# A change to a kernel

A Trainium2 kernel in raw Bass. Each change is traced through the code before it is run; then its result is given, and at the end why.

## The inputs

From the reference program:

~~~python
D_MODEL = 1024
BATCH = 1
SEQ = 512
DEPTH = 2
CHUNK = 64
N_MIXERS = 2
N_MLSTM = (DEPTH + 1) // 2
N_RGLRU = DEPTH // 2
ML_HEADS = 8
ML_QK_DIM = D_MODEL // 2 // ML_HEADS
ML_V_DIM = D_MODEL // ML_HEADS
ML_QK = ML_HEADS * ML_QK_DIM
ML_V = ML_HEADS * ML_V_DIM
ML_IN = 2 * ML_QK + 2 * ML_V + 2 * ML_HEADS
GATE_CAP = 15.0
ML_M_INIT = -1e30
LRU_WIDTH = D_MODEL
LRU_BLOCKS = 4
LRU_BLOCK = LRU_WIDTH // LRU_BLOCKS
CONV_WIDTH = 4
LRU_C = 8.0
_FF_RAW = -(-8 * D_MODEL // 3)
D_FF = -(-_FF_RAW // 256) * 256
EPS = 1e-6
kernel_name = "hybrid_mlstm_rglru_trunk"
~~~

The reference program's inputs, by name, type and shape:

~~~text
x: float32 [1, 512, 1024]
ml_w_in: float32 [1, 1024, 3088]
ml_b_if: float32 [1, 16]
ml_head_norm: float32 [1, 1024]
ml_w_out: float32 [1, 1024, 1024]
lru_w_in: float32 [1, 1024, 2048]
lru_conv_w: float32 [1, 4, 1024]
lru_conv_b: float32 [1, 1024]
lru_w_gate_a: float32 [1, 4, 256, 256]
lru_b_gate_a: float32 [1, 1024]
lru_w_gate_x: float32 [1, 4, 256, 256]
lru_b_gate_x: float32 [1, 1024]
lru_lambda: float32 [1, 1024]
lru_w_out: float32 [1, 1024, 1024]
norm_pre_mix: float32 [2, 1024]
norm_post_mix: float32 [2, 1024]
norm_pre_ffn: float32 [2, 1024]
norm_post_ffn: float32 [2, 1024]
ffn_w_gate: float32 [2, 1024, 2816]
ffn_w_up: float32 [2, 1024, 2816]
ffn_w_down: float32 [2, 2816, 1024]
~~~

## The kernel

This version passes the check below. Parts that the changes do not touch are left out, as marked.

~~~python
from contextlib import ExitStack
import numpy as np
import concourse.bass as bass
import concourse.mybir as mybir
F32 = mybir.dt.float32
F32R = mybir.dt.float32r
ALU = mybir.AluOpType
ACT = mybir.ActivationFunctionType
P = 128
D = 1024
S = 512
KT = D // P
TT = S // P
HALF = S // 2
HEADS = 8
DK = 64
DV = 128
# ... lines 18 to 21 left out
CONV = 4
FF = 2816
FT = FF // P
# ... lines 25 to 31 left out
N_UP0 = 16
N_DOWN0 = N_UP0 + 2 * FP
N_U = N_DOWN0 + 2 * KT
N_GB0 = N_U + 4
N_GA, N_GX = N_GB0 + 1, N_GB0 + 2
N_GB1 = N_GX + 1
N_RGOUT = N_GB1 + 3
N_UP1 = N_RGOUT + 4
N_DOWN1 = N_UP1 + 2 * FP
N_END = N_DOWN1 + 2 * KT
V_PREMIX, V_POSTMIX, V_PREFFN, V_POSTFFN, V_HEAD, V_CONVW, V_CONVB, V_LAM, V_BA = (
    0, 16, 32, 48, 64, 72, 104, 112, 120)
ITEMS_OUT = [(0, 0, 1, 0, S), (1, 1, 1, 0, S), (2, 2, 1, 0, S), (3, 3, 1, 0, S),
             (0, 4, 2, 0, HALF), (1, 6, 2, 0, HALF), (2, 4, 2, HALF, HALF), (3, 6, 2, HALF, HALF)]
ITEMS_DOWN = [(m % 2, m, 1, 0, S) for m in range(7)] + [(1, 7, 1, 0, HALF), (2, 7, 1, HALF, HALF)]
RESULT_BANKS = [(0, 3), (4, 6), (1, 2), (0, 3)]
def build(nc, a, out):
    ctx = ExitStack()
    with ctx:
        free = [-(-nc.sbuf_base // 64) * 64]
# ... lines 52 to 56 left out
        vt = sb("vt", [P, P])
# ... lines 58 to 65 left out
        xsh = sb("xsh", [P, KT, S], F32R)
        xsl = sb("xsl", [P, KT, S], F32R)
        y = sb("y", [P, KT, S])
        raw = [sb(f"raw{s}", [P, 2048]) for s in range(2)]
# ... lines 70 to 75 stand in the diff
        sil = sb("sil", [P, 2, S])
        prod = sb("prod", [P, 2, S])
        region = free[0]
        acth = sb("acth", [P, FT, S], F32R)
        actl = sb("actl", [P, FT, S], F32R)
        assert free[0] <= nc.sbuf_usable_end, (free[0], nc.sbuf_usable_end)
        end = free[0]
        free[0] = region
# ... lines 84 to 92 left out
        early = free[0]
        masked = [sb(f"masked{i}", [P, TT, P]) for i in range(2)]
        dec = sb("dec", [P, 1280])
        pt = [sb(f"pt{i}", [P, 1280]) for i in range(2)]
# ... lines 97 to 102 stand in the diff
        vrow2 = sb("vrow2", [KT, P])
        gw = sb("gw", [P, KT, 40])
        assert free[0] <= end
        free[0] = early
# ... lines 107 to 110 left out
        free[0] = region
        upad = sb("upad", [P, KT, CONV - 1 + S + 1])
        uc = sb("uc", [P, KT, S])
# ... lines 114 to 116 left out
        gel = sb("gel", [P, KT, S])
# ... lines 118 to 120 left out
        free[0] = at_uch
        la = sb("la", [P, KT, S])
        lt = sb("lt", [P, KT, S])
        free[0] = xs_at
        outT = sb("outT", [P, TT, D])
        bank = [ctx.enter_context(nc.psum_tensor(f"bank{i}", [P, 512], F32))[:, :] for i in range(8)]
        M = bank[:4]
        SUM = bank[4:6]
        ROW = bank[6:8]
        def sem(name):
            return ctx.enter_context(nc.semaphore(name))
# ... lines 132 to 138 left out
        w_used = sem("w_used")
        consts = sem("consts")
# ... lines 141 to 145 left out
        hx_a = sem("hx_a")
# ... lines 147 to 152 left out
        yroot = sem("yroot")
        ydiag = sem("ydiag")
        yrow = sem("yrow")
        yscaled = sem("yscaled")
        h_up = sem("h_up")
        h_sq = sem("h_sq")
        hsum = sem("hsum")
        hmean = sem("hmean")
        hroot = sem("hroot")
        hdiag = sem("hdiag")
        hrow = sem("hrow")
# ... lines 164 to 169 stand in the diff
        silu = sem("silu")
        prod_done = sem("prod_done")
        act_h = sem("act_h")
        act_l = sem("act_l")
# ... lines 174 to 194 left out
        yml_v = sem("yml_v")
        yml_p = sem("yml_p")
# ... lines 197 to 202 stand in the diff
        ul = sem("ul")
        gb_done = sem("gb_done")
        gb_out = sem("gb_out")
# ... lines 206 to 237 left out
        def item_ready(bd, i):
            n, base = first_block[bd], done_before[bd]
# ... lines 240 to 250 left out
        def u_ready(i):
            if i < 2:
                return u_done, i + 1
            if i < 4:
                return w_used, N_U + i - 1
            b = (i - 4) // 2
            return (u_done, 3 + b) if i % 2 == 0 else (w_used, N_U + 3 + b)
        def gb_ready(g, m):
            return (gb_done, g + 1) if m == 0 else (w_used, N_GB0 + 1 if g == 0 else N_GB1 + g)
        def ga_ready(m, g):
            return (ga_done, (KT - 1) * g + m + 1) if m < KT - 1 else (w_used, N_GA + g + 1)
        def gate_ready(layer, b, j, m):
            nu = (N_UP0, N_UP1)[layer]
            if m == 0:
                return (gate_done, up_done)[b], FP * layer + 1 + j
            return w_used, nu + 2 * j + b + 1
# ... lines 267 to 270 left out
        def _(sp):
            def load(n, src, c=BC, slot=None, wait=None, landed=None):
                s = n % 2 if slot is None else slot
                if wait is None:
                    wait = n - 1 if n >= 2 else None
# ... lines 276 to 332 left out
        def _(act):
            def hi(n, c=2048, slot=None, landed=None, used=None):
                s = n % 2 if slot is None else slot
                act.wait_ge(raw_in[s], 16 * (n // 2 + 1) if landed is None else landed)
                if used is None:
                    used = n - 1 if n >= 2 else None
                if used is not None:
                    act.wait_ge(w_used, used)
                act.activation(wh[s][:, 0:c], raw[s][:, 0:c], ACT.Copy).then_inc(hi_done, 1)
            def item(bd, i, bk, m0, nm, t0, nt, acc):
                act.wait_ge(*item_ready(bd, i))
                src = bank[bk][:, 0:nm * nt].rearrange("p (m t) -> p m t", m=nm)
# ... lines 345 to 348 left out
                act.activation(sqy[:, 0:nt] if nm == 1 else sq,
                               bank[bk][:, 0:nt] if nm == 1 else src, ACT.Square).then_inc(item_out, 1)
            def items(bd, which, lst):
# ... lines 352 to 364 stand in the diff
                    act.activation(xsh[:, k, q * HALF:(q + 1) * HALF], y[:, k, q * HALF:(q + 1) * HALF],
                                   ACT.Copy).then_inc(xh, 1)
# ... lines 367 to 384 stand in the diff
                bd = 2 * layer + 1
                with act.Fori(0, 3) as i:
                    for t in range(2):
                        hi(0, c, slot=0, landed=16 * ((nd + 2) // 2 + 1 + t) + 32 * i, used=nd + 1 + 2 * t + 4 * i)
# ... lines 389 to 391 left out
                hi(nd + 15, c)
                items(bd, [6], ITEMS_DOWN)
            def down_item(bd, i, t):
                act.wait_ge(w_used, first_block[bd] + 4 * i + 2 * t + 2)
# ... lines 396 to 412 stand in the diff
                               ACT.Square, accum_out=small[:, 16 + j:17 + j]).then_inc(xsum, 1)
            hi(0)
            for k in range(1, KT, 2):
                act.wait_ge(xT_done, k + 1)
                act.activation(h[:, k, :], bank[k][:, :], ACT.Copy).then_inc(hx_a, 1)
# ... lines 418 to 448 left out
            def square_nums(t):
# ... lines 450 to 452 left out
                for j in range(TT):
                    src = ROW[j // 2][:, (j % 2) * (DV + 1):(j % 2) * (DV + 1) + DV]
# ... lines 455 to 472 left out
            for t in range(HEADS):
                mix_hi(t)
                if t == HEADS - 3:
                    hi(13)
            items(0, [0, 1], ITEMS_OUT)
# ... lines 478 to 496 stand in the diff
            act.wait_ge(lam_v, 1)
# ... lines 498 to 524 stand in the diff
                act.activation(y[:, m, :], bank[2 + m % 2][:, :], ACT.Sigmoid,
                               bias=vt[:, V_BA + m:V_BA + m + 1]).then_inc(ga_out, 1)
            hi(N_GB1)
# ... lines 528 to 535 left out
            act.wait_ge(w_used, N_GX + 1)
            act.wait_ge(ga_out, 2 * KT)
            for m in range(KT):
                act.activation(la[:, m, :], y[:, m, :], ACT.Exp, scale=lamc[:, 4, m:m + 1])
                act.activation(lt[:, m, :], y[:, m, :], ACT.Tanh, scale=lamc[:, 5, m:m + 1]).then_inc(ab, 1)
            for m in range(0, KT, 4):
# ... lines 542 to 548 stand in the diff
                    hi(N_RGOUT)
            for m in range(KT):
                act.wait_ge(ry, m + 1)
                act.activation(xsh[:, m, :], lt[:, m, :], ACT.Copy).then_inc(ryh, 1)
            hi(N_RGOUT + 1)
            items(2, [0, 1], ITEMS_OUT)
# ... lines 555 to 561 stand in the diff
                act.wait_ge(oT, 2 * j + 2)
                act.activation(outT[:, j, 512:1024], bank[RESULT_BANKS[j][1]][:, :], ACT.Copy).then_inc(oc_a, 1)
        @block.gpsimd
        def _(pool):
            def root(dst, src, n, mean, mean_at, done):
                pool.wait_ge(mean, mean_at)
                pool.tensor_tensor(dst, src, expo[:, 0:n], ALU.pow).then_inc(done, 1)
            def ysq(bd, q):
                root(small[:, 4 + 2 * q:6 + 2 * q], small[:, 2 * q:2 * q + 2], 2, ymean, 2 * bd + q + 1, yroot)
# ... lines 571 to 582 left out
            def xs_lo(p, q):
                for k in range(1, KT, 2):
                    pool.wait_ge(xh, 16 * p + 8 * q + k + 1)
                    t = slice(q * HALF, (q + 1) * HALF)
                    pool.tensor_tensor(xsl[:, k, t], y[:, k, t], xsh[:, k, t].bitcast(F32),
                                       ALU.subtract).then_inc(xl_p, 1)
# ... lines 589 to 600 stand in the diff
            pool.memset(ones[:, :], 1.0).then_inc(consts, 1)
            pool.memset(expo[:, :], -0.5).then_inc(consts, 1)
            pool.memset(mask[:, :], 0.0).then_inc(consts, 1)
            pool.memset(sel[:, :, :], 0.0).then_inc(consts, 1)
            pool.memset(v[:, :, :, DV:DV + 1], 1.0).then_inc(consts, 1)
            pool.wait_ge(consts, 6)
# ... lines 607 to 642 left out
        def _(dve):
            def lo(n, c=2048, slot=None, count=None):
                s = n % 2 if slot is None else slot
                dve.wait_ge(hi_done, n + 1 if count is None else count)
                dve.tensor_tensor(wl[s][:, 0:c], raw[s][:, 0:c], wh[s][:, 0:c].bitcast(F32),
                                  ALU.subtract).then_inc(lo_done, 1)
            def mix_lo(k, hi_at, src, done):
                dve.wait_ge(hi_at, k + 1)
                dve.tensor_tensor(xsl[:, k, :], src[:, k, :], xsh[:, k, :].bitcast(F32),
# ... lines 652 to 658 stand in the diff
                dve.tensor_scalar(diag[:, 0, :], ident[:, :], small[:, col:col + 1], None, ALU.mult)
                dve.tensor_scalar(diag[:, 1, :], ident[:, :], small[:, col + 1:col + 2], None, ALU.mult).then_inc(done, 1)
# ... lines 661 to 664 left out
            def accumulate(bd, i, lst):
                _, m0, nm, t0, nt = lst[i]
# ... lines 667 to 671 left out
            def ymeans(bd, q):
                dve.wait_ge(ysum, 2 * bd + q + 1)
                mean(small[:, 2 * q:2 * q + 2], SUM[q][:, 0:2], ymean)
            def scale_y(bd, q, g):
                dve.wait_ge(yrow, 2 * bd + q + 1)
                t = slice(q * HALF, (q + 1) * HALF)
                for k in range(KT):
                    dve.scalar_tensor_tensor(out=y[:, k, t], in0=y[:, k, t], scalar=vt[:, g + k:g + k + 1],
                                             in1=ROW[q][:, 0:HALF], op0=ALU.mult, op1=ALU.mult).then_inc(yscaled, 1)
# ... lines 681 to 683 left out
            def xs_build(p, q, g):
                dve.wait_ge(hrow, 2 * p + q + 1)
                t = slice(q * HALF, (q + 1) * HALF)
                def low(k):
                    dve.wait_ge(xh, 16 * p + 8 * q + k + 1)
                    dve.tensor_tensor(xsl[:, k, t], y[:, k, t], xsh[:, k, t].bitcast(F32),
                                      ALU.subtract).then_inc(xl_v, 1)
                for k in range(KT):
                    dve.scalar_tensor_tensor(out=y[:, k, t], in0=h[:, k, t], scalar=vt[:, g + k:g + k + 1],
                                             in1=ROW[q][:, HALF:S], op0=ALU.mult, op1=ALU.mult).then_inc(xf, 1)
# ... lines 694 to 699 stand in the diff
                for i in a_items:
                    accumulate(bd, i, lst)
                ymeans(bd, 0)
# ... lines 703 to 755 stand in the diff
                c = DKT * P
                with dve.Fori(0, 6) as m:
                    lo(0, c, slot=0, count=nd + 3 + 2 * m)
                    lo(0, c, slot=1, count=nd + 4 + 2 * m)
# ... lines 760 to 765 left out
            for k in range(0, KT, 2):
                dve.wait_ge(xT_done, k + 1)
                dve.tensor_copy(h[:, k, :], bank[k][:, :]).then_inc(hx_v, 1)
            for q in range(2):
                dve.wait_ge(xsum, 2 * q + 2)
                mean(small[:, 8 + 2 * q:10 + 2 * q], small[:, 16 + 2 * q:18 + 2 * q], hmean)
            dve.wait_ge(vT_done, 1)
# ... lines 773 to 786 stand in the diff
            def q_out(i):
                dve.wait_ge(*in_ready(i))
                q, m0 = i // 2, 2 * (i % 2)
                dve.tensor_scalar(qT[:, m0:m0 + 2, q * HALF:(q + 1) * HALF],
                                  bank[i][:, :].rearrange("p (m t) -> p m t", m=2), float(DK) ** -0.5, None,
                                  ALU.mult).then_inc(in_v, 1)
# ... lines 793 to 855 left out
            def denominators(t):
# ... lines 857 to 860 left out
                for b in range(2):
                    src = ROW[b][:, 0:2 * (DV + 1)].rearrange("p (j c) -> p j c", j=2)[:, :, DV]
# ... lines 863 to 871 left out
            def normalise(t):
# ... lines 873 to 875 left out
                for j in range(TT):
                    src = ROW[j // 2][:, (j % 2) * (DV + 1):(j % 2) * (DV + 1) + DV]
# ... lines 878 to 900 left out
            for i in range(4):
                if i % 2:
                    lo(14 + i // 2)
                accumulate(0, i, ITEMS_OUT)
# ... lines 905 to 933 stand in the diff
                                     op0=ALU.add, op1=ALU.subtract).then_inc(upz, 1)
            dve.wait_ge(upz, 2)
            dve.tensor_tensor(lamc[:, 4, :], lamc[:, 4, :], lamc[:, 5, :], ALU.mult).then_inc(upz, 1)
            dve.wait_ge(upz, 3)
            dve.tensor_tensor(lamc[:, 3, :], lamc[:, 4, :], lamc[:, 3, :], ALU.subtract).then_inc(upz, 1)
# ... lines 939 to 943 left out
            dve.tensor_scalar(lamc[:, 5, :], lamc[:, 2, :], -LRU_C, None, ALU.mult).then_inc(lam_v, 1)
            lo(N_GX)
            for m in range(KT):
                if m == 2:
                    lo(N_GB1)
                dve.wait_ge(ga_out, KT + m + 1)
# ... lines 950 to 955 stand in the diff
                dve.wait_ge(rsq, m + 1)
                dve.scalar_tensor_tensor(out=lt[:, m, :], in0=y[:, m, :], scalar=1.0, in1=lt[:, m, :],
                                         op0=ALU.add, op1=ALU.mult).then_inc(one_a2, 1)
            for m in range(KT):
                dve.wait_ge(roots, m // 4 + 1)
                dve.wait_ge(iu, m + 1)
                dve.tensor_tensor(uc[:, m, :], lt[:, m, :], uc[:, m, :], ALU.mult).then_inc(rsq, 1)
                dve.wait_ge(rsq, KT + 2 * m + 1)
                dve.tensor_tensor_scan(out=y[:, m, :], data0=la[:, m, :], data1=uc[:, m, :], initial=0.0,
                                       op0=ALU.mult, op1=ALU.add).then_inc(rsq, 1)
# ... lines 966 to 975 stand in the diff
            clear_acc(2)
            for i in range(4):
                if i % 2:
                    lo(N_RGOUT + 2 + i // 2)
# ... lines 980 to 996 left out
        def _(pe):
            def products(dst, sh, sl, mh, ml, first, last):
# ... lines 999 to 1007 stand in the diff
                    last = products(dst, kview(wh[s])[:, k, c], kview(wl[s])[:, k, c],
                                    xsh[:, k, t0:t0 + nt], xsl[:, k, t0:t0 + nt], k == 0, k == KT - 1)
                return last
            def full_block(n, banks, done, waits=None, ready=None):
# ... lines 1012 to 1024 left out
            def row_y(bd, q):
                pe.wait_ge(ydiag, 2 * bd + q + 1)
                pe.matmul(ROW[q][:, 0:HALF], ones[:, :], diag[:, :, :].rearrange("p a t -> p (a t)"),
                          start=True, stop=True).then_inc(yrow, 1)
            def sum_h(bd, q):
                for k in range(KT):
                    pe.wait_ge(h_sq, 16 * bd + 8 * q + k + 1)
                    for j in range(2):
# ... lines 1033 to 1039 stand in the diff
            def mix_ready(even, odd):
# ... lines 1041 to 1047 stand in the diff
                return ready
            def first_two(n, p, done, bd=None):
                dn = done if isinstance(done, tuple) else (done, done)
# ... lines 1051 to 1069 stand in the diff
                sum_y(bd, 1, accs_before[bd] + 1 + acc_ops(lst[:nb]))
            def sum_y_a(bd):
                lst, na, _ = accs_after[bd]
                sum_y(bd, 0, accs_before[bd] + 1 + acc_ops(lst[:na]))
            def out_proj(bd, n, ready):
                base = items_before[bd]
                full_block(n, [M[0], M[1]], item_done, ready=ready)
                full_block(n + 1, [M[2], M[3]], item_done)
                for b in range(2):
                    pe.wait_ge(lo_done, n + 3 + b)
                    pe.wait_ge(item_out, base + b + 1)
                    for mm in range(2):
                        last = split_block(n + 2 + b, mm, M[b][:, mm * HALF:(mm + 1) * HALF], 0, HALF)
                    last.then_inc(item_done, 1)
# ... lines 1084 to 1100 stand in the diff
                                    kk == 0, kk == FT - 1)
                return last
            def ffn(layer, nu, nd):
                base = 22 * layer
                bd = 2 * layer + 1
                first_two(nu, bd, (gate_done, up_done), bd - 1)
                with pe.Fori(1, FP) as j:
                    for b, done in ((0, gate_done), (1, up_done)):
# ... lines 1109 to 1125 stand in the diff
                    for t in range(2):
                        pe.wait_ge(item_out, it - 1 + t + 2 * i)
                        for part in range(2):
                            pe.wait_ge(lo_done, nd + 1 + part + 2 * t + 4 * i)
                            if part:
                                pe.wait_ge(act_l, base + 22)
                            down_part(part, part, M[t][:, :], 0, S).then_inc(w_used, 1)
                pe.wait_ge(item_out, it + 5)
                for part in range(2):
                    pe.wait_ge(lo_done, nd + 13 + part)
                    down_part(part, part, M[0][:, :], 0, S).then_inc(w_used, 1)
                pe.wait_ge(item_out, it + 6)
                for part in range(2):
# ... lines 1139 to 1153 stand in the diff
                for k in range(KT):
                    last = pe.transpose(bank[k][:, j * P:(j + 1) * P], xin[:, j, k * P:(k + 1) * P], ident[:, :])
                    if j == TT - 1:
                        last.then_inc(xT_done, 1)
            pe.wait_ge(vec_in, 160)
            pe.wait_ge(hx_v, 1)
# ... lines 1160 to 1168 stand in the diff
            for k in range(KT):
                last = pe.matmul(SUM[0][0:40, :], gw[:, k, :], y[:, k, :], start=(k == 0), stop=(k == KT - 1))
            last.then_inc(gates_mm, 1)
            for b in range(2):
                full_block(N_K + b, [M[2 * b], M[2 * b + 1]], in_done,
                           waits=lambda mm, b=b: pe.wait_ge(in_v, 2 * b + mm + 1))
# ... lines 1175 to 1195 left out
            def scores(t):
# ... lines 1197 to 1201 left out
                for i in (0, 1, 2, 3):
                    dst = [M[0][:, :], M[1][:, 0:384], M[2][:, 0:256], M[1][:, 384:512]][i]
# ... lines 1204 to 1271 left out
            for q in range(2):
# ... lines 1273 to 1275 left out
                for jj in range(2):
                    j = 2 * q + jj
                    for b in range(2):
                        dst = RESULT_BANKS[j][b]
# ... lines 1280 to 1305 left out
~~~

## The check

Each version is built for the chip and then run in the instruction-level simulator with its race detector on. The run must end, and the outputs must be finite and agree with the reference within bounds. A version can fail by a data race, a semaphore race, a deadlock, NaN or inf, wrong values, a read of memory that it has not written, or a refusal by the build. The simulator fills memory that was never written with NaN and refuses most reads of bytes that still belong to an earlier tile.

## Change 1, to the kernel above

~~~diff
--- before.py
+++ after.py
@@ -70,6 +70,7 @@
         wh = [sb(f"wh{s}", [P, 2048], F32R) for s in range(2)]
         wl = [sb(f"wl{s}", [P, 2048], F32R) for s in range(2)]
         sqy = sb("sqy", [P, S])
+        hrow_s = sqy
         accy = sb("accy", [P, S])
         hsq = sb("hsq", [P, KT, HALF])
         diag = sb("diag", [P, 2, P])
@@ -97,6 +98,7 @@
         nsc = [sb(f"nsc{i}", [P, TT, DV]) for i in range(2)]
         den = sb("den", [P, 2, 4, TT])
         assert free[0] <= end, (free[0], end)
+        diag_b = sil[:, 0, 0:HALF].rearrange("p (a t) -> p a t", a=2)
         free[0] = early
         xin = sb("xin", [P, TT, D])
         vrow = sb("vrow", [P, P])
@@ -164,6 +166,10 @@
         xf = sem("xf")
         xh = sem("xh")
         xl_v = sem("xl_v")
+        xl = sem("xl")
+        row_in = sem("row_in")
+        gate_in = sem("gate_in")
+        up_in = sem("up_in")
         xl_p = sem("xl_p")
         gate_done = sem("gate_done")
         up_done = sem("up_done")
@@ -197,6 +203,8 @@
         kz = sem("kz")
         u_done = sem("u_done")
         u_out = sem("u_out")
+        uc_out = sem("uc_out")
+        gb_in = sem("gb_in")
         upz = sem("upz")
         conv = sem("conv")
         uh = sem("uh")
@@ -352,13 +360,17 @@
                 for i in which:
                     item(bd, i, *lst[i],
                          accs_before[bd] + 1 + acc_ops(lst[:i]))
-            def squares_h(bd, q):
-                if q == 1 or bd:
-                    act.wait_ge(hsum, 2 * bd + q + 0)
+            def next_input(bd, q, g, n=None):
                 for k in range(KT):
                     act.wait_ge(h_up, 16 * bd + 8 * q + k + 1)
+                    act.activation(xsh[:, k, q * HALF:(q + 1) * HALF], h[:, k, q * HALF:(q + 1) * HALF],
+                                   ACT.Copy, scale=vt[:, g + k:g + k + 1]).then_inc(xh, 1)
+                    if k == 0 and (q == 1 or bd):
+                        act.wait_ge(hsum, 2 * bd + q)
                     act.activation(hsq[:, k, :], h[:, k, q * HALF:(q + 1) * HALF],
                                    ACT.Square).then_inc(h_sq, 1)
+                    if n is not None and k == 2:
+                        hi(n)
             def xs_hi(p, q):
                 for k in range(KT):
                     act.wait_ge(xf, 16 * p + 8 * q + k + 1)
@@ -367,18 +379,14 @@
             def ffn(layer, nu, nd):
                 base = 22 * layer
                 for q in range(2):
-                    act.wait_ge(*gate_ready(layer, 0, 0, q))
-                    if layer or q:
-                        act.wait_ge(prod_done, base + q)
-                    act.activation(sil[:, :, 0:HALF], bank[2 * q][:, :].rearrange("p (m t) -> p m t", m=2),
-                                   ACT.Silu).then_inc(silu, 1)
+                    act.wait_ge(gate_in, base + q + 1)
+                    act.activation(sil[:, :, 0:HALF], sil[:, :, 0:HALF], ACT.Silu).then_inc(silu, 1)
                 with act.Fori(1, FP) as j:
                     hi(0, slot=0, landed=16 * (nu // 2 + 1) + 16 * j, used=nu - 1 + 2 * j)
+                    for m in range(2):
+                        act.wait_ge(gate_in, base + 2 * j + m + 1)
+                        act.activation(sil[:, m, :], sil[:, m, :], ACT.Silu).then_inc(silu, 1)
                     hi(1, slot=1, landed=16 * (nu // 2 + 1) + 16 * j, used=nu + 2 * j)
-                    for m in range(2):
-                        act.wait_ge(*gate_ready(layer, 0, j, m))
-                        act.wait_ge(prod_done, base + 2 * j)
-                        act.activation(sil[:, m, :], bank[m][:, :], ACT.Silu).then_inc(silu, 1)
                 c = DKT * P
                 hi(nd, c)
                 hi(nd + 1, c)
@@ -396,17 +404,14 @@
                 act.activation(y[:, bass.ds(2 * i + t, 1), :].rearrange("p a t -> p (a t)"), bank[t][:, :], ACT.Copy)
                 act.wait_ge(item_acc, accs_before[bd] + 1 + 2 * i + t)
                 act.activation(sqy[:, :], bank[t][:, :], ACT.Square).then_inc(item_out, 1)
-            def boundary(bd, lst, n):
+            def boundary(bd, lst, n, g):
                 a_items = [i for i in range(len(lst)) if lst[i][4] == HALF and lst[i][3] == 0]
                 b_items = [i for i in range(len(lst)) if lst[i][4] == HALF and lst[i][3] == HALF]
                 items(bd, a_items + b_items[:-1], lst)
-                hi(n)
-                squares_h(bd, 0)
+                next_input(bd, 0, g, n)
                 items(bd, b_items[-1:], lst)
                 hi(n + 1)
-                xs_hi(bd + 1, 0)
-                squares_h(bd, 1)
-                xs_hi(bd + 1, 1)
+                next_input(bd, 1, g)
             for j in range(TT):
                 act.wait_ge(x_in[j], 16)
                 act.activation(y[:, 2 * j:2 * j + 2, :], xin[:, j, :].rearrange("p (a t) -> p a t", a=2),
@@ -478,19 +483,18 @@
             hi(14)
             items(0, [2, 3], ITEMS_OUT)
             hi(15)
-            boundary(0, ITEMS_OUT, N_UP0)
+            boundary(0, ITEMS_OUT, N_UP0, V_PREFFN)
             ffn(0, N_UP0, N_DOWN0)
-            boundary(1, ITEMS_DOWN, N_U)
+            boundary(1, ITEMS_DOWN, N_U, V_PREMIX + KT)
             CW3 = V_CONVW + 3 * KT
-            def u_evac(k0, nk, t0, nt, bk, i):
-                act.wait_ge(*u_ready(i))
+            def last_tap(k0, nk, t0, nt, i):
+                act.wait_ge(u_out, i + 1)
                 for m in range(nk):
-                    k, src = k0 + m, bank[bk][:, m * nt:(m + 1) * nt]
-                    act.activation(upad[:, k, CONV - 1 + t0:CONV - 1 + t0 + nt], src, ACT.Copy)
-                    last = act.activation(uc[:, k, t0:t0 + nt], src, ACT.Identity,
-                                          scale=vt[:, CW3 + k:CW3 + k + 1],
+                    k = k0 + m
+                    last = act.activation(uc[:, k, t0:t0 + nt], upad[:, k, CONV - 1 + t0:CONV - 1 + t0 + nt],
+                                          ACT.Identity, scale=vt[:, CW3 + k:CW3 + k + 1],
                                           bias=vt[:, V_CONVB + k:V_CONVB + k + 1])
-                last.then_inc(u_out, 1)
+                last.then_inc(uc_out, 1)
             def u_hi(k):
                 act.wait_ge(conv, 3 * k + 3)
                 act.activation(uch[:, k, :], uc[:, k, :], ACT.Copy).then_inc(uh, 1)
@@ -498,27 +502,27 @@
             act.activation(lamc[:, 1, :], lamc[:, 0, :], ACT.Exp, scale=-1.0).then_inc(lam_a, 1)
             act.wait_ge(lam_v, 2)
             act.activation(lamc[:, 3, :], lamc[:, 2, :], ACT.Ln).then_inc(lam_a, 1)
-            u_evac(0, 2, 0, HALF, 0, 0)
-            u_evac(2, 2, 0, HALF, 1, 1)
-            u_evac(0, 2, HALF, HALF, 2, 2)
+            last_tap(0, 2, 0, HALF, 0)
+            last_tap(2, 2, 0, HALF, 1)
             hi(N_U + 2)
-            u_evac(2, 2, HALF, HALF, 3, 3)
+            last_tap(0, 2, HALF, HALF, 2)
+            last_tap(2, 2, HALF, HALF, 3)
             hi(N_U + 3)
             for k in range(4):
                 u_hi(k)
             for k in (4, 5):
-                u_evac(k, 1, 0, S, k - 4, k)
+                last_tap(k, 1, 0, S, k)
             hi(N_GB0)
             for k in (6, 7):
-                u_evac(k, 1, 0, S, k - 4, k)
+                last_tap(k, 1, 0, S, k)
             hi(N_GA)
             for k in range(4, 8):
                 u_hi(k)
-            def gelu(g, b0):
+            def gelu(g):
                 for m in range(2):
-                    act.wait_ge(*gb_ready(g, m))
-                    act.activation(gel[:, 2 * g + m, :], bank[b0 + m][:, :], ACT.Gelu_apprx_tanh).then_inc(gb_out, 1)
-            gelu(0, 0)
+                    act.wait_ge(gb_in, 2 * g + m + 1)
+                    act.activation(gel[:, 2 * g + m, :], gel[:, 2 * g + m, :], ACT.Gelu_apprx_tanh).then_inc(gb_out, 1)
+            gelu(0)
             hi(N_GX)
             for m in range(KT):
                 act.wait_ge(*ga_ready(m, 0))
@@ -542,7 +546,7 @@
                 act.wait_ge(one_a2, m + 4)
                 act.activation(lt[:, m:m + 4, :], lt[:, m:m + 4, :], ACT.Sqrt).then_inc(roots, 1)
             for g in range(1, 4):
-                gelu(g, [None, 0, 2, 0][g])
+                gelu(g)
                 if g == 1:
                     hi(N_GB1 + 2)
                 if g == 2:
@@ -555,7 +559,7 @@
             hi(N_RGOUT + 2)
             items(2, [2, 3], ITEMS_OUT)
             hi(N_RGOUT + 3)
-            boundary(2, ITEMS_OUT, N_UP1)
+            boundary(2, ITEMS_OUT, N_UP1, V_PREFFN + KT)
             ffn(1, N_UP1, N_DOWN1)
             items(3, [7, 8], ITEMS_DOWN)
             for j in range(TT):
@@ -589,12 +593,10 @@
             def boundary(bd):
                 ysq(bd, 0)
                 residual(bd, 0)
+                ysq(bd, 1)
                 hsqr(bd + 1, 0)
-                ysq(bd, 1)
-                xs_lo(bd + 1, 0)
                 residual(bd, 1)
                 hsqr(bd + 1, 1)
-                xs_lo(bd + 1, 1)
             pool.memset(gw[:, :, :], 0.0).then_inc(cz, 1)
             pool.memset(bif[:, :], 0.0).then_inc(cz, 1)
             pool.memset(ident[:, :], 0.0).then_inc(consts, 1)
@@ -652,7 +654,7 @@
                                   ALU.subtract).then_inc(done, 1)
             def mean(dst, src, done):
                 dve.tensor_scalar(dst, src, 1.0 / D, EPS, ALU.mult, ALU.add).then_inc(done, 1)
-            def to_diag(col, wait, at, done, free, free_at):
+            def to_diag(col, wait, at, done, free, free_at, diag=diag):
                 dve.wait_ge(wait, at)
                 if free is not None:
                     dve.wait_ge(free, free_at)
@@ -694,6 +696,24 @@
                     if k >= 2 and k % 2 == 0:
                         low(k - 2)
                 low(6)
+            def next_input(bd, q, g_post, g_pre, n=None):
+                dve.wait_ge(yrow, 2 * bd + q + 1)
+                t = slice(q * HALF, (q + 1) * HALF)
+                for k in range(KT + 3):
+                    if k < KT:
+                        dve.scalar_tensor_tensor(out=y[:, k, t], in0=y[:, k, t], scalar=vt[:, g_post + k:g_post + k + 1],
+                                                 in1=ROW[q][:, 0:HALF], op0=ALU.mult, op1=ALU.mult).then_inc(yscaled, 1)
+                    if k >= 3:
+                        i = k - 3
+                        dve.wait_ge(xh, 16 * (bd + 1) + 8 * q + i + 1)
+                        dve.scalar_tensor_tensor(out=xsl[:, i, t], in0=h[:, i, t], scalar=vt[:, g_pre + i:g_pre + i + 1],
+                                                 in1=xsh[:, i, t].bitcast(F32), op0=ALU.mult,
+                                                 op1=ALU.subtract).then_inc(xl, 1)
+                        if n is not None and i == 2:
+                            lo(n)
+            def row_copy(bd, q):
+                dve.wait_ge(hrow, 2 * bd + q + 3)
+                dve.tensor_copy(hrow_s[:, q * HALF:(q + 1) * HALF], ROW[q][:, HALF:S]).then_inc(row_in, 1)
             def boundary(bd, lst, n, g_post, g_pre):
                 a_items = [i for i in range(len(lst)) if lst[i][4] == HALF and lst[i][3] == 0]
                 b_items = [i for i in range(len(lst)) if lst[i][4] == HALF and lst[i][3] == HALF]
@@ -703,53 +723,62 @@
                 to_diag(4, yroot, 2 * bd + 1, ydiag, hrow, 2 * bd + 2)
                 for i in b_items[:-1]:
                     accumulate(bd, i, lst)
-                scale_y(bd, 0, g_post)
-                lo(n)
+                next_input(bd, 0, g_post, g_pre, n)
                 accumulate(bd, b_items[-1], lst)
+                ymeans(bd, 1)
+                lo(n + 1)
+                to_diag(6, yroot, 2 * bd + 2, ydiag, yrow, 2 * bd + 1)
                 hmeans(bd, 0)
-                to_diag(12, hroot, 2 * bd + 3, hdiag, yrow, 2 * bd + 1)
-                ymeans(bd, 1)
-                xs_build(bd + 1, 0, g_pre)
-                to_diag(6, yroot, 2 * bd + 2, ydiag, hrow, 2 * bd + 3)
-                lo(n + 1)
-                scale_y(bd, 1, g_post)
+                next_input(bd, 1, g_post, g_pre)
+                to_diag(12, hroot, 2 * bd + 3, hdiag, yrow, 2 * bd + 2)
+                row_copy(bd, 0)
                 hmeans(bd, 1)
-                to_diag(14, hroot, 2 * bd + 4, hdiag, yrow, 2 * bd + 2)
-                xs_build(bd + 1, 1, g_pre)
+                to_diag(14, hroot, 2 * bd + 4, hdiag, hrow, 2 * bd + 3)
             def ffn(layer, nu, nd):
                 base = 22 * layer
+                row = 4 * layer
+                def rounded(dst_h, dst_l, src, n):
+                    dve.wait_ge(prod_done, n)
+                    dve.tensor_copy(dst_h, src).then_inc(act_h, 1)
+                    dve.wait_ge(act_h, n)
+                    dve.tensor_tensor(dst_l, src, dst_h.bitcast(F32), ALU.subtract).then_inc(act_l, 1)
                 def half(q):
                     t = slice(q * HALF, (q + 1) * HALF)
-                    up = bank[2 * q + 1][:, :].rearrange("p (m t) -> p m t", m=2)
+                    gate, up = (bank[2 * q + i][:, :].rearrange("p (m t) -> p m t", m=2) for i in range(2))
+                    r = hrow_s[:, None, t].to_broadcast([P, 2, HALF])
                     n = base + q + 1
+                    dve.wait_ge(*gate_ready(layer, 0, 0, q))
+                    dve.wait_ge(row_in, row + q + 1)
+                    if layer or q:
+                        dve.wait_ge(act_l, n - 1)
+                    dve.tensor_tensor(sil[:, :, 0:HALF], gate, r, ALU.mult).then_inc(gate_in, 1)
                     dve.wait_ge(*gate_ready(layer, 1, 0, q))
+                    dve.tensor_tensor(prod[:, :, 0:HALF], up, r, ALU.mult).then_inc(up_in, 1)
+                    dve.wait_ge(up_in, n)
                     dve.wait_ge(silu, n)
-                    if q:
-                        dve.wait_ge(act_l, n - 1)
-                    dve.tensor_tensor(prod[:, :, 0:HALF], sil[:, :, 0:HALF], up, ALU.mult).then_inc(prod_done, 1)
-                    dve.wait_ge(prod_done, n)
-                    dve.tensor_copy(acth[:, 0:2, t], prod[:, :, 0:HALF]).then_inc(act_h, 1)
-                    dve.wait_ge(act_h, n)
-                    dve.tensor_tensor(actl[:, 0:2, t], prod[:, :, 0:HALF], acth[:, 0:2, t].bitcast(F32),
-                                      ALU.subtract).then_inc(act_l, 1)
+                    dve.tensor_tensor(prod[:, :, 0:HALF], sil[:, :, 0:HALF], prod[:, :, 0:HALF],
+                                      ALU.mult).then_inc(prod_done, 1)
+                    rounded(acth[:, 0:2, t], actl[:, 0:2, t], prod[:, :, 0:HALF], n)
                 half(0)
+                row_copy(2 * layer, 1)
+                half(1)
                 lo(nu + 2)
-                half(1)
                 lo(nu + 3)
                 with dve.Fori(1, FP) as j:
+                    for m in range(2):
+                        dve.wait_ge(*gate_ready(layer, 0, j, m))
+                        dve.wait_ge(act_l, base + 2 * j)
+                        dve.tensor_tensor(sil[:, m, :], bank[m][:, :], hrow_s[:, :], ALU.mult).then_inc(gate_in, 1)
                     lo(0, slot=0, count=nu + 3 + 2 * j)
                     for m in range(2):
                         n = base + 2 * j + m + 1
                         dve.wait_ge(*gate_ready(layer, 1, j, m))
+                        dve.tensor_tensor(prod[:, m, :], bank[2 + m][:, :], hrow_s[:, :], ALU.mult).then_inc(up_in, 1)
+                        dve.wait_ge(up_in, n)
                         dve.wait_ge(silu, n)
-                        dve.wait_ge(act_l, n - 1)
-                        dve.tensor_tensor(prod[:, m, :], sil[:, m, :], bank[2 + m][:, :], ALU.mult).then_inc(prod_done, 1)
-                        dst_h = acth[:, bass.ds(2 * j + m, 1), :].rearrange("p a t -> p (a t)")
-                        dst_l = actl[:, bass.ds(2 * j + m, 1), :].rearrange("p a t -> p (a t)")
-                        dve.wait_ge(prod_done, n)
-                        dve.tensor_copy(dst_h, prod[:, m, :]).then_inc(act_h, 1)
-                        dve.wait_ge(act_h, n)
-                        dve.tensor_tensor(dst_l, prod[:, m, :], dst_h.bitcast(F32), ALU.subtract).then_inc(act_l, 1)
+                        dve.tensor_tensor(prod[:, m, :], sil[:, m, :], prod[:, m, :], ALU.mult).then_inc(prod_done, 1)
+                        rounded(acth[:, bass.ds(2 * j + m, 1), :].rearrange("p a t -> p (a t)"),
+                                actl[:, bass.ds(2 * j + m, 1), :].rearrange("p a t -> p (a t)"), prod[:, m, :], n)
                     lo(0, slot=1, count=nu + 4 + 2 * j)
                 bd = 2 * layer + 1
                 clear_acc(bd)
@@ -773,14 +802,14 @@
             dve.tensor_copy(vt[:, :], bank[0][:, 0:P])
             dve.tensor_copy(vx[:, :], bank[0][:, P:P + KT]).then_inc(v_ready, 1)
             dve.wait_ge(v_ready, 1)
+            dve.wait_ge(consts, 9)
+            to_diag(12, hroot, 1, hdiag, None, 0)
+            to_diag(14, hroot, 2, hdiag, None, 0, diag=diag_b)
             lo(0)
-            dve.wait_ge(consts, 9)
             dve.wait_ge(hx_a, 4)
             dve.wait_ge(hx_v, 4)
-            to_diag(12, hroot, 1, hdiag, None, 0)
             xs_build(0, 0, V_PREMIX)
             lo(1)
-            to_diag(14, hroot, 2, hdiag, hrow, 1)
             xs_build(0, 1, V_PREMIX)
             dve.wait_ge(gw_in, 64)
             dve.tensor_scalar(bif[0:40, 1:2], bif[0:40, 0:1], 1.0 / GATE_CAP, None, ALU.mult).then_inc(g_v, 1)
@@ -905,29 +934,53 @@
             boundary(0, ITEMS_OUT, N_UP0, V_POSTMIX, V_PREFFN)
             ffn(0, N_UP0, N_DOWN0)
             boundary(1, ITEMS_DOWN, N_U, V_POSTFFN, V_PREMIX + KT)
+            row_copy(1, 1)
             dve.scalar_tensor_tensor(out=lamc[:, 0, :], in0=vt[:, V_LAM:V_LAM + KT], scalar=-1.0,
                                      in1=vt[:, V_LAM:V_LAM + KT], op0=ALU.mult, op1=ALU.max).then_inc(lam_v, 1)
             dve.wait_ge(lam_a, 1)
             dve.tensor_scalar(lamc[:, 2, :], lamc[:, 1, :], 1.0, None, ALU.add).then_inc(lam_v, 1)
             dve.memset(upad[:, :, 0:CONV - 1], 0.0).then_inc(upz, 1)
             dve.wait_ge(upz, 1)
+            def u_in(k0, nk, t0, nt, bk, i):
+                dve.wait_ge(*u_ready(i))
+                dve.wait_ge(row_in, 4)
+                if nk == 1:
+                    dve.tensor_tensor(upad[:, k0, CONV - 1:CONV - 1 + S], bank[bk][:, :], hrow_s[:, :],
+                                      ALU.mult).then_inc(u_out, 1)
+                else:
+                    dve.tensor_tensor(upad[:, k0:k0 + nk, CONV - 1 + t0:CONV - 1 + t0 + nt],
+                                      bank[bk][:, :].rearrange("p (m t) -> p m t", m=2),
+                                      hrow_s[:, None, t0:t0 + nt].to_broadcast([P, nk, nt]), ALU.mult).then_inc(u_out, 1)
+            def gb_row(g, b0):
+                for m in range(2):
+                    dve.wait_ge(*gb_ready(g, m))
+                    dve.tensor_tensor(gel[:, 2 * g + m, :], bank[b0 + m][:, :], hrow_s[:, :],
+                                      ALU.mult).then_inc(gb_in, 1)
             def convolve(k, ready):
-                dve.wait_ge(u_out, ready)
+                dve.wait_ge(uc_out, ready)
                 for j in range(CONV - 1):
                     if j:
                         dve.wait_ge(conv, 3 * k + j)
                     w = V_CONVW + j * KT + k
                     dve.scalar_tensor_tensor(out=uc[:, k, :], in0=upad[:, k, j:j + S], scalar=vt[:, w:w + 1],
                                              in1=uc[:, k, :], op0=ALU.mult, op1=ALU.add).then_inc(conv, 1)
+            for i in range(4):
+                u_in(2 * (i % 2), 2, HALF * (i // 2), HALF, i, i)
+                if i == 2:
+                    lo(N_U + 2)
             for k in range(KT):
-                if k == 1:
-                    lo(N_U + 2)
-                if k == 3:
+                if k == 2:
                     lo(N_U + 3)
+                if k == 4:
+                    u_in(4, 1, 0, S, 0, 4)
+                    u_in(5, 1, 0, S, 1, 5)
                 if k == 6:
                     lo(N_GB0)
+                    u_in(6, 1, 0, S, 2, 6)
+                    u_in(7, 1, 0, S, 3, 7)
                 convolve(k, 3 if k < 2 else 4 if k < 4 else k + 1)
             lo(N_GA)
+            gb_row(0, 0)
             dve.wait_ge(lam_a, 2)
             dve.reciprocal(lamc[:, 4, :], lamc[:, 2, :])
             dve.scalar_tensor_tensor(out=lamc[:, 5, :], in0=lamc[:, 2, :], scalar=-1.0, in1=lamc[:, 1, :],
@@ -950,6 +1003,7 @@
                 dve.wait_ge(ul, m + 1)
                 dve.tensor_tensor(uc[:, m, :], uc[:, m, :], sgi[:, m % 2, :], ALU.mult).then_inc(iu, 1)
             lo(N_GB1 + 1)
+            gb_row(1, 0)
             for m in range(KT):
                 dve.wait_ge(ab, m + 1)
                 dve.tensor_tensor(y[:, m, :], la[:, m, :], la[:, m, :], ALU.mult).then_inc(rsq, 1)
@@ -966,10 +1020,12 @@
                 dve.wait_ge(rsq, KT + 2 * m + 2)
                 dve.wait_ge(gb_out, m + 1)
                 dve.tensor_tensor(lt[:, m, :], y[:, m, :], gel[:, m, :], ALU.mult).then_inc(ry, 1)
+                if m == 1:
+                    lo(N_GB1 + 2)
+                    gb_row(2, 2)
                 if m == 3:
-                    lo(N_GB1 + 2)
-                if m == 5:
                     lo(N_RGOUT)
+                    gb_row(3, 0)
             for k in range(0, KT, 2):
                 mix_lo(k, ryh, lt, ryl_v)
             lo(N_RGOUT + 1)
@@ -999,9 +1055,11 @@
                 pe.matmul(dst, sh, mh, start=first, stop=False)
                 pe.matmul(dst, sh, ml, start=False, stop=False)
                 return pe.matmul(dst, sl, mh, start=False, stop=last)
-            def split_block(n, mm, dst, t0, nt, ready=None):
+            def split_block(n, mm, dst, t0, nt, ready=None, between={}):
                 s = n % 2
                 for k in range(KT):
+                    if k in between:
+                        between[k]()
                     if ready is not None:
                         ready(k)
                     c = slice(mm * P, (mm + 1) * P)
@@ -1033,7 +1091,7 @@
                         last = pe.matmul(SUM[q][:, 4 + j:5 + j], hsq[:, k, j * P:(j + 1) * P], ones[:, 0:1],
                                          start=(k == 0 and j == 0), stop=(k == KT - 1), skip_group_check=True)
                 last.then_inc(hsum, 1)
-            def row_h(p, q):
+            def row_h(p, q, diag=diag):
                 pe.wait_ge(hdiag, 2 * p + q + 1)
                 pe.matmul(ROW[q][:, HALF:S], ones[:, :], diag[:, :, :].rearrange("p a t -> p (a t)"),
                           start=True, stop=True).then_inc(hrow, 1)
@@ -1041,7 +1099,9 @@
                 return lambda k: pe.wait_ge(odd if k % 2 else even, k // 2 + 1)
             def xs_ready(p, q):
                 def ready(k):
-                    if k % 2 == 0:
+                    if p:
+                        pe.wait_ge(xl, 16 * (p - 1) + 8 * q + k + 1)
+                    elif k % 2 == 0:
                         pe.wait_ge(xl_v, 8 * p + 4 * q + k // 2 + 1)
                     else:
                         pe.wait_ge(xl_p, 8 * p + 4 * q + k // 2 + 1)
@@ -1051,19 +1111,25 @@
                 for b in range(2):
                     pe.wait_ge(lo_done, n + b + 1)
                     for mm in range(2):
+                        between = {}
+                        if bd is not None and b == 0 and mm == 1:
+                            between = {0: lambda: sum_y_b(bd)}
+                        if bd is not None and b == 1 and mm == 0:
+                            between = {0: lambda: sum_h(bd, 0), 4: lambda: row_y(bd, 1)}
                         last = split_block(n + b, mm, M[b][:, mm * HALF:(mm + 1) * HALF], 0, HALF,
-                                           xs_ready(p, 0) if b == 0 and mm == 0 else None)
-                        if bd is not None and b == 0 and mm == 0:
-                            row_y(bd, 1)
+                                           xs_ready(p, 0) if b == 0 and mm == 0 else None, between)
                     last.then_inc(dn[b], 1)
-                if bd is not None:
-                    sum_h(bd, 1)
-                    row_h(p, 1)
                 for b in range(2):
                     for mm in range(2):
                         last = split_block(n + b, mm, M[2 + b][:, mm * HALF:(mm + 1) * HALF], HALF, HALF,
                                            xs_ready(p, 1) if b == 0 and mm == 0 else None)
                     last.then_inc(w_used, 1)
+                    if bd is not None:
+                        if b == 0:
+                            row_h(p, 0)
+                            sum_h(bd, 1)
+                        else:
+                            row_h(p, 1)
             accs_after = {0: (ITEMS_OUT, 6, 8), 1: (ITEMS_DOWN, 8, 9), 2: (ITEMS_OUT, 6, 8), 3: (ITEMS_DOWN, 8, 9)}
             def sum_y_b(bd):
                 lst, _, nb = accs_after[bd]
@@ -1084,17 +1150,16 @@
                 for b in range(2):
                     pe.wait_ge(item_out, base + b + 3)
                     for mm in range(2):
-                        last = split_block(n + 2 + b, mm, M[2 + b][:, mm * HALF:(mm + 1) * HALF], HALF, HALF)
-                        if b == 0 and mm == 0:
-                            sum_y_a(bd)
+                        between = {}
+                        if b == 0 and mm == 1:
+                            between = {0: lambda: sum_y_a(bd), 5: lambda: row_y(bd, 0)}
+                        last = split_block(n + 2 + b, mm, M[2 + b][:, mm * HALF:(mm + 1) * HALF], HALF, HALF,
+                                           between=between)
                     last.then_inc(w_used, 1)
-                    if b == 0:
-                        row_y(bd, 0)
-                sum_h(bd, 0)
-                sum_y_b(bd)
-                row_h(bd + 1, 0)
-            def down_part(s, part, dst, t0, nt):
+            def down_part(s, part, dst, t0, nt, between={}):
                 for k in range(DKT):
+                    if k in between:
+                        between[k]()
                     kk = part * DKT + k
                     last = products(dst, kview(wh[s], P)[:, k, :], kview(wl[s], P)[:, k, :],
                                     acth[:, kk, t0:t0 + nt], actl[:, kk, t0:t0 + nt],
@@ -1109,17 +1174,17 @@
                         pe.wait_ge(lo_done, nu + 1 + b + 2 * j)
                         for mm in range(2):
                             if b == 0:
-                                pe.wait_ge(silu, base + 2 * j - 1 + mm)
+                                pe.wait_ge(gate_in, base + 2 * j - 1 + mm)
                                 if mm:
-                                    pe.wait_ge(prod_done, base + 2 * j - 1)
+                                    pe.wait_ge(up_in, base + 2 * j - 1)
                             else:
-                                pe.wait_ge(prod_done, base + 2 * j - 1 + mm)
+                                pe.wait_ge(up_in, base + 2 * j - 1 + mm)
                             for k in range(KT):
                                 c = slice(mm * P, (mm + 1) * P)
                                 last = products(M[2 * b + mm][:, :], kview(wh[b])[:, k, c], kview(wl[b])[:, k, c],
                                                 xsh[:, k, :], xsl[:, k, :], k == 0, k == KT - 1)
                             last.then_inc(w_used if mm else done, 1)
-                pe.wait_ge(silu, base + 22)
+                pe.wait_ge(gate_in, base + 22)
                 pe.wait_ge(act_l, base + 20)
                 it = items_before[bd]
                 with pe.Fori(0, 3) as i:
@@ -1139,15 +1204,10 @@
                     pe.wait_ge(lo_done, nd + 15 + part)
                     last = down_part(part, part, M[1][:, 0:HALF], 0, HALF)
                 last.then_inc(item_done, 1)
-                pe.wait_ge(prod_done, base + 22)
-                down_part(0, 0, M[2][:, 0:HALF], HALF, HALF).then_inc(w_used, 1)
-                sum_y_a(bd)
+                pe.wait_ge(up_in, base + 22)
+                down_part(0, 0, M[2][:, 0:HALF], HALF, HALF,
+                          {5: lambda: sum_y_a(bd), 9: lambda: row_y(bd, 0)}).then_inc(w_used, 1)
                 down_part(1, 1, M[2][:, 0:HALF], HALF, HALF).then_inc(w_used, 1)
-                row_y(bd, 0)
-                if layer == 0:
-                    sum_h(bd, 0)
-                    sum_y_b(bd)
-                    row_h(bd + 1, 0)
             pe.wait_ge(consts, 9)
             for j in range(TT):
                 pe.wait_ge(x_in[j], 16)
@@ -1160,9 +1220,9 @@
             pe.transpose(bank[0][:, 0:P], vrow[:, :], ident[:, :])
             pe.transpose(bank[0][:, P:P + KT], vrow2[:, :], ident[0:KT, 0:KT]).then_inc(vT_done, 1)
             pe.wait_ge(hx_v, 4)
+            pe.wait_ge(hx_a, 4)
             row_h(0, 0)
-            pe.wait_ge(hx_a, 4)
-            row_h(0, 1)
+            row_h(0, 1, diag_b)
             pe.wait_ge(v_ready, 1)
             first_two(N_Q, 0, in_done)
             pe.wait_ge(gw_in, 64)
~~~

### Trace

1. Hunks in order.
 - Allocation: `hrow_s = sqy` aliases the squares buffer, and `diag_b` is a view of `sil[:, 0, 0:HALF]`.
 - Semaphores: new `xl`, `row_in`, `gate_in`, `up_in`, `uc_out`, `gb_in`.
 - ACT: `next_input` replaces `squares_h`/`xs_hi` at boundaries. In `ffn`, `Silu` runs in place on `sil`, and in the `Fori` it moves between the two `hi` calls. `last_tap` and `gelu` read SBUF instead of PSUM.
 - Pool: `xs_lo` leaves `boundary`, and `ysq(bd, 1)` comes earlier.
 - DVE: `next_input`, `row_copy`, a new `boundary` order, an `ffn` that multiplies gate and up by `hrow_s`, plus `u_in` and `gb_row`; `to_diag` takes a `diag`.
 - PE: `between` hooks place `sum_y_*`, `row_y` and `sum_h` inside blocks; `row_h` moves after the matmuls; `ffn` waits use `gate_in`/`up_in`.

2. Does `hrow_s` lose data to ACT squares? `sqy` is written by `item` and `down_item`. The last accumulate of boundary 0 is item 7. `sum_y_b` waits for the accumulation count of all eight items before `ysum`, and `ymeans(bd, 1)` on DVE waits for that `ysum`. `row_copy(bd, 0)` stands later on DVE, so the old square has been consumed. The next write to `sqy` is the first down item, whose PE block waits `act_l, base + 22`; every `hrow_s` read of the layer precedes that count. In the second mixer, ACT's `gelu(3)` waits `gb_in` 8 before `items(2, ...)`. The alias holds.

3. `diag_b` in `sil`: `sil` is allocated before `region`, and its first other writer is ACT's Tanh into `tg` (`sil[0:40, 0, :]`), which waits `gates_mm` 1, raised by PE after `row_h(0, 1, diag_b)`. PE now waits both `hx_v, 4` and `hx_a, 4` before writing ROW. `to_diag(14, hroot, 2, ...)` now precedes `xs_build(0, 0)`; whether Pool's startup produces hroot 2 before needing `xh` is decided in the omitted Pool lines 607 to 642, so it stays open.

4. Boundary 0, is there a cycle? PE in `out_proj` reaches `sum_y_a(0)` at k=0 of b=0, mm=1, and `row_y(0, 0)` at k=5. DVE does accumulates 4 and 5, `ymeans`, then `to_diag(4, yroot, 1, ydiag, hrow, 2)`; hrow 2 comes from startup. ACT supplies items 4 and 5 without needing that row. So yrow reaches 1.
 DVE `next_input(0, 0)` scales k=0,1,2, then at k=3 waits xh 17. ACT waits `h_up` 1, which Pool's residual gives after the scaled y, and increments xh to 17. At k=2 ACT does `hi(16)`, needing w_used 15, which PE gives after block 14. DVE's `lo(16)` at i=2 then sees hi_done 17. No cycle.

5. Second half: ACT does item 7, then `hi(17)`. DVE accumulates item 7, and PE's `sum_y_b` at b=0, mm=1 gives ysum 2. `lo(17)` lets PE enter b=1, where `sum_h(0, 0)` gives hsum 1 and `row_y(0, 1)` waits ydiag 2 from `to_diag(6, ...)`, placed before `hmeans(0, 0)`. Pool's order, `ysq(bd, 1)` before `hsqr(bd + 1, 0)`, matches. Then xl 9 to 16 are made, `to_diag(12, hroot, 3, hdiag, yrow, 2)` feeds `row_h(1, 0)`, `sum_h(0, 1)` feeds `hmeans(0, 1)`, and `row_h(1, 1)` gives hrow 4. The boundary completes.

6. Are bytes still in use overwritten there? ACT writes the first half of `xsh` after `h_up`, which follows yrow 1, which PE issues after its first-half matmuls; the Trainium skill states that matmuls start and complete in program order. M[2] and M[3] are rewritten only after `sum_y_b`, hence after items 6 and 7 were accumulated. These accesses are ordered.

7. `ffn(0)` with nu=16, base=0. On entry hi_done is 18 (blocks 0 to 17). ACT first does two in-place silus on gate_in 1 and 2. DVE does `half(0)` (gate_in 1), `row_copy(0, 1)` with hrow 4, then `half(1)` (gate_in 2). row_in is 2 by then, matching `row + q + 1`. `silu`, `up_in`, `prod_done`, `act_h` and `act_l` each reach 2.

8. The loop's entry: does ACT's new order match DVE's? ACT, first trip j=1:
 - `hi(0, slot=0, landed=..., used=nu - 1 + 2 * j)`: block 18, used 17, hi_done becomes 19.
 - `act.wait_ge(gate_in, base + 2 * j + m + 1)` with m=0: gate_in must be 3.
 - Only after both silus comes `hi(1, slot=1, ...)`: block 19, hi_done 20.
 
 DVE after `half(1)`: `lo(nu + 2)` waits hi_done 19, which is met. `lo(nu + 3)` runs `dve.wait_ge(hi_done, n + 1 if count is None else count)` with n=19, so hi_done must be 20. The first gate multiply that makes gate_in 3 is inside the following `with dve.Fori(1, FP) as j:`.

9. Can anything else break this? `gate_in` is incremented only by `half`, twice per layer, and by the loop, so it stands at 2. `hi_done` is incremented only by ACT's `hi`, and the one that makes it 20 is behind the gate_in 3 wait on the same engine stream. ACT waits for DVE's gate_in 3; DVE waits for ACT's hi_done 20. The old text had both `hi` calls before the silus, so `lo(nu + 3)` was then satisfied.

10. Is the block numbering off by one? For j=1, `landed` is 16*(8+1)+16 = 160 for slot 0; the generic formula for block 18 is 16*(9+1) = 160. Ten trips give blocks 18 to 37, and `hi(nd, c)` follows with nd = 38 when FP is 11 (FT = 22, two row tiles per block). PE confirms it: trip 1 waits `lo_done` nu+3 for b=0. The second `hi` of trip 1 is therefore indeed block 19, the one `lo(nu + 3)` requires. A middle trip shows the same shape: DVE's `lo(0, slot=1, count=nu + 4 + 2 * j)` at j=5 waits hi_done 30, which ACT makes in trip 6 after gate_in 13, a value DVE makes only in its trip 6.

11. Remaining places. PE `down_part` hooks at 5 and 9 lie within 11 steps, and `row_y` there depends on `to_diag(4, ...)`, directly after `ymeans(bd, 0)`. `u_in` waits row_in 4, which `row_copy(1, 1)` gives, and `convolve` waits `uc_out`. `last_tap` reads `upad` after `u_out`. The multiplies take one PSUM input and one SBUF input, which VectorE allows. No fault here is met sooner.

12. Weighing: the crossed waits of steps 8 and 9 depend on no timing. They bind at the first trip of layer 0's up-projection loop, before any output is stored from it. ACT and DVE would stop there for ever, and PE would follow on lo_done. The startup question of step 3 could only be another stall. The forecast is a deadlock.

Verdict before the run: it deadlocks (chance of passing: 3 in 100).

### Result

The version deadlocked.

~~~text
DeadlockException: Deadlock detected!
simulate(): machine quiescent with 19 timeline(s) still parked — deadlock:
  core 0 I-1325: parked on SemWait { wait: SyncWait { sync_type: semaphore, id: 124, ant_name: Some("ymean"), wait_mode: sem_ge_imm, wait_value: Some(3), wait_reg: None }, receive_overhead_ns: 35 }
  core 0 I-187: parked on SemWait { wait: SyncWait { sync_type: semaphore, id: 110, ant_name: Some("lo_done"), wait_mode: sem_ge_reg, wait_value: None, wait_reg: Some("SP_tmp_184") }, receive_overhead_ns: 0 }
  core 0 I-1991: parked on SemWait { wait: SyncWait { sync_type: semaphore, id: 109, ant_name: Some("hi_done"), wait_mode: sem_ge_imm, wait_value: Some(20), wait_reg: None }, receive_overhead_ns: 7 }
[cut]
~~~

## Trying a fix

Step 8 found it: the parked wait for `hi_done` 20 is DVE's `lo(nu + 3)`, `nu` = 16. In ACT's first trip the silus stand before `hi(1, slot=1, ...)`. The repair must make both `hi` calls precede them, in each trip and both layers.

~~~diff
--- before.py
+++ after.py
@@ -384,8 +384,8 @@
                 with act.Fori(1, FP) as j:
                     hi(0, slot=0, landed=16 * (nu // 2 + 1) + 16 * j, used=nu - 1 + 2 * j)
+                    hi(1, slot=1, landed=16 * (nu // 2 + 1) + 16 * j, used=nu + 2 * j)
                     for m in range(2):
                         act.wait_ge(gate_in, base + 2 * j + m + 1)
                         act.activation(sil[:, m, :], sil[:, m, :], ACT.Silu).then_inc(silu, 1)
-                    hi(1, slot=1, landed=16 * (nu // 2 + 1) + 16 * j, used=nu + 2 * j)
                 c = DKT * P
                 hi(nd, c)
~~~

In trip j the moved `hi` waits `w_used` at `nu + 2 * j`, the end of PE's preceding up block, whose evacuation waits stop at trip j - 2. None needs a silu of trip j, so the cycle is gone, and no count changes. The run never reached the down projection, the second boundary or the second mixer; their printed waits agree, but a race or stall there, partly in left-out lines, remains possible. Chance of passing: 80 in 100.

The patched version passed the check.

The run confirms that the patched version ends and agrees with the reference in the simulator; it was not run on a chip. The patch cures the fault: the missing increment no longer stands behind the wait. It gives up the change's placing of the two Silus between the `hi` calls. The plan's "must" was too strict: moving DVE's slot 1 `lo` calls, the prologue's `lo(nu + 3)` included, behind the gate multiplies that ACT awaits could also break the cycle (not tried). The same `ffn` serves both layers, so the one edit mends both. The other hunks passed together; none was tested alone.

## Why change 1 failed

The rule: a wait blocks everything behind it on its engine. Before the change, both `hi` calls stood ahead of the Silus, whose waits in the first trip named PE's results and the products of the two halves, nothing that DVE makes after `lo(nu + 3)`. The Trainium skill's page on debugging hangs lists unsatisfiable semaphore waits as a cause, so a chip would hang too (not run).

The trace in hindsight. The forecast was right for the right cause. Steps 8 and 9 decided it, and step 10 confirmed the count; those three hold when recounted. Step 4 has a slip that changes nothing: DVE's `next_input` scales k=3 as well before it waits xh 17.

Step 3 left open whether hroot 2 comes in time at startup. The failing run stopped far beyond startup, and the patched version keeps those lines and passes, so that doubt is settled for the simulator. Steps 3, 10 and 11 touch left-out lines: Pool's startup, and the values of FP and DKT inferred from `FT`. The verdict does not need them.

To carry over. When a wait is put ahead of an increment on one queue, follow what the awaited value needs through every engine, with each trip and any peeled prologue before the loop. None of it may need that increment or one behind it.
